# A change to a kernel

A Trainium2 kernel in Tile. Each change is traced through the code before it is run; then its result is given, and at the end why.

## The inputs

From the reference program:

~~~python
D_MODEL = 1024
BATCH = 1
SEQ = 512
DEPTH = 1
DEC_BATCH = 1
DEC_SEQ = 2048
PAST_LEN = 128
HEAD_DIM = 64
DIFF_HEADS = D_MODEL // (4 * HEAD_DIM)
DIFF_VDIM = 2 * HEAD_DIM
DIFF_WIDTH = DIFF_HEADS * DIFF_VDIM
SWA_HEADS = D_MODEL // (2 * HEAD_DIM)
SWA_KV_HEADS = SWA_HEADS // 4
SWA_GROUP = SWA_HEADS // SWA_KV_HEADS
SWA_WIDTH = SWA_HEADS * HEAD_DIM
MIX_WIDTH = DIFF_WIDTH + SWA_WIDTH
WINDOW = 128
BLOCK = 128
QBLOCK = 128
N_EXPERTS = 16
EXPERT_FF = 1024
CAPACITY_FACTOR = 2
ROPE_THETA = 10000.0
EPS = 1e-6
W_DQ = DIFF_HEADS * 2 * HEAD_DIM
W_DK = DIFF_HEADS * 2 * HEAD_DIM
W_DV = DIFF_WIDTH
W_SQ = SWA_HEADS * HEAD_DIM
W_SK = SWA_KV_HEADS * HEAD_DIM
W_SV = SWA_KV_HEADS * HEAD_DIM
IN_WIDTH = W_DQ + W_DK + W_DV + W_SQ + W_SK + W_SV
kernel_name = "hymba_diff_band_gqa_expert_choice_encoder"
_drawn_inputs = setup_inputs
def setup_inputs(seed: int = 0) -> dict:
    key = jax.random.key(seed)
    ks = jax.random.split(key, 24)
    f32 = jnp.float32
    nrm = lambda k, shape, s: jax.random.normal(k, shape, f32) * s
    gain = lambda k, shape: 1.0 + 0.05 * jax.random.normal(k, shape, f32)
    return {
        "x_prompt": nrm(ks[0], (BATCH, SEQ, D_MODEL), 1.0),
        "x_sample": nrm(ks[1], (DEC_BATCH, DEC_SEQ, D_MODEL), 1.0),
        "attn_norm": gain(ks[2], (DEPTH, D_MODEL)),
        "w_in": nrm(ks[3], (DEPTH, D_MODEL, IN_WIDTH), D_MODEL ** -0.5),
        "diff_q_norm": gain(ks[4], (DEPTH, HEAD_DIM)),
        "diff_k_norm": gain(ks[5], (DEPTH, HEAD_DIM)),
        "lambda_q1": nrm(ks[6], (DEPTH, HEAD_DIM), 0.1),
        "lambda_k1": nrm(ks[7], (DEPTH, HEAD_DIM), 0.1),
        "lambda_q2": nrm(ks[8], (DEPTH, HEAD_DIM), 0.1),
        "lambda_k2": nrm(ks[9], (DEPTH, HEAD_DIM), 0.1),
        "diff_subln": gain(ks[10], (DEPTH, DIFF_VDIM)),
        "swa_q_norm": gain(ks[11], (DEPTH, HEAD_DIM)),
        "swa_k_norm": gain(ks[12], (DEPTH, HEAD_DIM)),
        "swa_sink": nrm(ks[13], (DEPTH, SWA_HEADS), 0.5),
        "w_out": nrm(ks[14], (DEPTH, MIX_WIDTH, D_MODEL), MIX_WIDTH ** -0.5),
        "ffn_norm": gain(ks[15], (DEPTH, D_MODEL)),
        "w_router": nrm(ks[16], (DEPTH, D_MODEL, N_EXPERTS), D_MODEL ** -0.5),
        "w_gate": nrm(ks[17], (DEPTH, N_EXPERTS, D_MODEL, EXPERT_FF), D_MODEL ** -0.5),
        "w_up": nrm(ks[18], (DEPTH, N_EXPERTS, D_MODEL, EXPERT_FF), D_MODEL ** -0.5),
        "w_down": nrm(ks[19], (DEPTH, N_EXPERTS, EXPERT_FF, D_MODEL), EXPERT_FF ** -0.5),
    }
def setup_inputs(seed=0):
    import zlib
    import numpy as np
    out = dict(_drawn_inputs(seed))
    spreads = {}
    factors = {'lambda_q1': 87.24,
     'lambda_k2': 100.924,
     'swa_q_norm': 6.672,
     'swa_k_norm': 8.0,
     'swa_sink': 8.0,
     'lambda_k1': 3.313}
    for name, (base, spread) in spreads.items():
        noise = np.random.default_rng([zlib.crc32(name.encode()), seed]).standard_normal(out[name].shape)
        drawn = base * np.exp(spread * noise) if base else spread * noise
        out[name] = __import__('jax').numpy.asarray(drawn.astype(out[name].dtype))
    for name, factor in factors.items():
        out[name] = (out[name] * factor).astype(out[name].dtype)
    return out
~~~

## The kernel

This version passes the check below. Parts that the changes do not touch are left out, as marked.

~~~python
import math
from contextlib import ExitStack
import concourse.bass as bass
import concourse.tile as tile
from concourse import mybir
from concourse.masks import make_identity
F32 = mybir.dt.float32
F32R = mybir.dt.float32r
BF = mybir.dt.bfloat16
I32 = mybir.dt.int32
AF = mybir.ActivationFunctionType
OP = mybir.AluOpType
# ... lines 13 to 19 left out
NS, NP = 16, 4
NB = NS + NP
T = NB * P
HEADS = 4
# ... lines 24 to 31 left out
class Plan:
# ... lines 33 to 60 left out
    def run(s):
        n = len(s.ops)
        after = [[] for _ in range(n)]
        left = [len(o[4]) for o in s.ops]
        for i, o in enumerate(s.ops):
# ... lines 66 to 72 left out
        for _ in range(n):
# ... lines 74 to 80 left out
            t, _, i, e = best
# ... lines 82 to 92 left out
def hybrid_encoder_kernel(tc, a, out_s, out_p):
# ... lines 94 to 102 left out
    with ctx:
# ... lines 104 to 107 left out
        q_d = dram.tile([HEADS, 2, P, T], F32, name="q_d")
        k_d = dram.tile([HEADS, 2, P, T], F32, name="k_d")
# ... lines 110 to 113 left out
        n2p_d = dram.tile([NP * P, D], F32, name="n2p_d")
        rstd_all = keep.tile([P, NB], F32, name="rstd_all")
        epsx_all = keep.tile([P, NB], F32, name="epsx_all")
# ... lines 117 to 146 left out
        with ExitStack() as st:
# ... lines 148 to 241 left out
            def split_pairs(pk, q, n):
                for h in range(n):
                    nc.tensor.transpose(pk[:, h, :], q[:, h * P:(h + 1) * P], ident)
                hl = wk.tile([P, HEADS, 2, P], F32R, name="hl")
# ... lines 246 to 248 left out
            def store_pairs(dst, q, b):
                pk = ps1.tile([P, HEADS, P], F32, name="pk", tag="pk")
                hl = split_pairs(pk, q, HEADS)
# ... lines 252 to 353 left out
            def consts_1():
# ... lines 355 to 362 left out
                for i, n in enumerate(("q1", "k1", "q2", "k2")):
# ... lines 364 to 376 left out
            SQ, SV, SM, RK, RQ, M8, PS, PT, PO, BO = ({} for _ in range(10))
            for b in range(3, NB):
                end = b == NB - 1
# ... lines 380 to 399 left out
                nxt = (b + 1) % NB
# ... lines 401 to 410 left out
                if b + 2 < NB:
# ... lines 412 to 415 left out
                xr[(b + 2) % NB] = load_xr((b + 2) % NB)
                if b == NB - 3:
                    raws = [load_w(a["w_in"][3], h) for h in range(2)]
                if b == NB - 2:
# ... lines 420 to 430 left out
            sq2 = w1[:, 2 * KD * 256 + n:].rearrange("p (h r t) -> p h r t", h=HEADS, r=2)
# ... lines 432 to 436 left out
            proj(z0, X[0], wv, 512, lambda k: store_pairs(q_d, R[NB - 1, 0][0], NB - 1) if k == 7 else None)
            for k in range(KD):
                split_k(wkv, kv_raw[:, k, :], k)
            rope_b(R[NB - 1, 1])
# ... lines 441 to 455 left out
            def store_k2(b):
                pk = ps1.tile([P, HEADS, P], F32, name="pk", tag="pk")
# ... lines 458 to 469 left out
            def store_qi(b, i):
                half = [slice(r * HD, (r + 1) * HD) for r in range(2)]
                if i == 0:
                    pk = PS[b] = ps1.tile([P, HEADS, P], F32, name="pk", tag="pk")
                    for p in range(HEADS):
                        nc.tensor.transpose(pk[:, p, :], RQ[b][0][:, p * P:(p + 1) * P], ident)
                elif i == 1:
                    SQ[b] = sq2 if b % 2 else smp.tile([P, HEADS, 2, P], F32R, name="sqs", bufs=1)
# ... lines 478 to 484 left out
            def window(b):
                first, last = (0, NS - 1) if b < NS else (NS, NB - 1)
# ... lines 487 to 557 left out
            def band_o(b, g, i):
                po = PO[b, g].rearrange("p c i t -> p (c i) t")
                if i == 0:
                    o = BO[b, g] = wk.tile([P, 4, P], F32, name="bo", tag="vv" if b < NB - 1 else "t2")
# ... lines 562 to 590 left out
            def at(dt, f, *args):
                events.append((clock[0] + dt, len(events), f, args))
# ... lines 593 to 619 left out
            def band_ops(b, h):
# ... lines 621 to 638 left out
                if h % 4 == 3:
                    ops += [(40, e, d, [po], [o], r, band_o, g, i) for i, (e, d, r) in enumerate(
                        (("act", 0.55, ("vv" if b < NB - 1 else "t2", 2, o)), ("dve", 0.6, None), ("pool", 1.1, None)))]
                return ops
            def band(b):
                for h in range(8):
                    for dt, _, _, _, _, _, f, *args in band_ops(b, h):
                        at(5 * h + dt, f, b, *args)
            def drain():
                left = {(f, args) for _, _, f, args in events if f is not None}
                ops = [(40 * b + 5 * h + op[0], b, h, op) for b in range(NB - 3, NB) for h in range(8) for op in band_ops(b, h)]
                pl = Plan()
                for i, (e, d) in enumerate((("pe", 0.45), ("act", 1.0), ("dve", 1.1))):
                    pl.op(0, e, d, store_qi, NB - 1, i, w=[("q", NB - 1)])
                for _, b, h, (_, e, d, r, w, ring, f, *args) in sorted(ops, key=lambda op: op[0]):
                    if b > NB - 3 or (f, (b, *args)) in left:
# ... lines 655 to 660 left out
            store_pairs(k_d, R[NB - 1, 1][0], NB - 1)
# ... lines 662 to 665 left out
            for b in range(1, NB):
                if b + 2 < NB:
                    xr[b + 2] = load_xr(b + 2)
                if b + 1 < NB:
# ... lines 670 to 682 left out
        with ExitStack() as st:
# ... lines 684 to 707 left out
            def load_prompt(h):
                t = pp.tile([P, 6, NP * P], F32R, name="ph")
# ... lines 710 to 714 left out
                v = pp.tile([P, NP, P], F32, name="pv")
# ... lines 716 to 718 left out
            class Unit:
                small = False
                def __init__(u, n, h, i):
                    u.n, u.h, u.i, u.nb = n, h, i, NP if u.small else NS
# ... lines 723 to 818 left out
                def plan_out(u, op, v, p):
# ... lines 820 to 824 left out
                    for i, (e, d) in enumerate((("dve", 0.27), ("act", 0.3), ("dve", 0.13), ("pool", 0.5), ("dve", 0.27))):
                        op("f", e, d, u.fin, i, r=[o] if i == 0 else [], w=[f])
                    late = u.h == HEADS - 1 and u.i >= u.nb - 4
                    op("f", "pool" if late else "sp", 1.1 if late else 0.1, u.store, late, r=[f], w=[("st", u.n)])
            class Prompt(Unit):
                small = True
                def q(u):
                    u.S = pss.tile([P, 2, 512], F32, name="s", bufs=1)
                    for c in range(2):
                        u.qk(u.S[:, c], c, 0)
                def m(u):
                    u.mx = wk.tile([P, 2], F32, name="pmx")
                    nc.vector.tensor_reduce(u.mx, u.S, axis=AX, op=OP.max)
                    nc.vector.tensor_scalar(u.mx, u.mx, -SCALE, None, op0=OP.mult)
                def keys(u, c, hl, k0):
                    return prompts[u.h][0][:, c, hl]
                def values(u, kb):
                    return prompts[u.h][2][:, kb, :]
                def exp(u):
                    u.pr = [pp.tile([P, NP * P], F32, name=f"p{c}") for c in range(2)]
                    u.r = wk.tile([P, 2], F32, name="cr")
                    for c in range(2):
                        nc.scalar.activation(u.pr[c], u.S[:, c], AF.Exp, bias=u.mx[:, c:c + 1], scale=SCALE,
                                             accum_out=u.r[:, c:c + 1])
                def start(u):
                    u.q()
                    u.m()
                    at(2, u.exp)
                    at(3, u.ratio)
                    for i in range(2):
                        at(3, u.combine_p, i)
                    at(11, u.t, 0)
                    at(11, u.tc, 0)
                    at(12, u.pv, 0)
                    for i, dt in enumerate((12, 12, 14, 14, 16)):
                        at(dt, u.fin, i)
                    at(16, u.store, False)
# ... lines 862 to 874 left out
            def load_mx(b):
                tok = slice(b * P, (b + 1) * P)
                mix = mxp.tile([P, 512], F32, name="mix")
                nc.sync.dma_start(mix, do_d[tok, :])
                mixT = mxp.tile([P, 4, P], F32, name="mixT")
                nc.sync.dma_start(mixT, so_d[:, tok].rearrange("(k p) t -> p k t", p=P))
                return mix, mixT
# ... lines 882 to 887 left out
            def first_mx():
                MX[0], MX[1] = load_mx(0), load_mx(1)
                load_res(0)
            def first_t():
                MT[0] = mt_tiles()
                first["t"] = ps1.tile([P, 4, P], F32, name="cpt")
                for k in range(4):
                    nc.tensor.transpose(first["t"][:, k, :], MX[0][0][:, k * P:(k + 1) * P], ident)
            def first_split(i):
                src = first["t"] if i < 2 else MX[0][1]
# ... lines 898 to 908 left out
            H, N2, NT_, MT, MX, RT, first = ({} for _ in range(7))
# ... lines 910 to 918 left out
            stream = [(h, i) for h in range(HEADS) for i in range(NS // 4)]
# ... lines 920 to 924 left out
            late = NS * (HEADS - 1)
            for h in range(HEADS):
                for i in range(NS):
                    if h * NS + i == late + NS - 3:
                        pl.op(-1, "load", 2, first_mx, w=["mx"], r=[("st", late + j) for j in range(4)])
                        pl.op(late + NS - 4, "pe", 0.44, first_t, r=["mx"], w=["mt"], ring=("t", 1, "mt"))
                        for j, (e, d) in enumerate((("act", 0.5), ("dve", 0.6), ("act", 0.6), ("pool", 1.25))):
# ... lines 932 to 935 left out
                    if i == 3 and h + 1 < HEADS:
# ... lines 937 to 953 left out
        affp = keep.tile([P, NP, E], F32, name="affp")
        slots = keep.tile([P, NS, E], F32, name="slots")
        slotp = keep.tile([P, NP, E], F32, name="slotp")
        auxs = keep.tile([P, NS, E, 5], BF, name="auxs")
        auxp = keep.tile([P, NP, E, 5], BF, name="auxp")
# ... lines 959 to 964 left out
        affpT = tk.tile([P, NP * P], F32, name="affpT")
# ... lines 966 to 1043 left out
        for e in range(E):
            one = [((e, f), a["w_gu"][e, f]) for f in range(FC)]
            one += [((e, FC + q), a["w_dn"][e, q // 2, q % 2]) for q in range(4)]
            if e == 1:
                both = zip(one[:FC], chunks[:FC])
# ... lines 1049 to 1058 left out
        def w_split(part=None):
# ... lines 1060 to 1082 left out
        def onehot_p(x):
            x.ohp = wkE.tile([P, NP, 2 * CP], BF, name="ohp", bufs=1)
            for b in range(NP):
                nc.vector.tensor_scalar(x.ohp[:, b, :], iota_p, slotp[:, b, x.e:x.e + 1], None, op0=OP.is_equal)
        def pick(x, g0, g1):
# ... lines 1088 to 1094 left out
            for gi in range(g0, g1):
                nb = NS if gi < 2 else NP
# ... lines 1097 to 1128 left out
        with ExitStack() as st:
# ... lines 1130 to 1140 left out
                hi, lo = mt_tiles()
                pt = ps.tile([P, 4, P], F32, name="cpt")
                for k in range(4):
                    nc.tensor.transpose(pt[:, k, :], mx[0][:, k * P:(k + 1) * P], ident)
                split_w(hi[:, :4], lo[:, :4], pt)
                nc.scalar.activation(hi[:, 4:], mx[1], AF.Copy)
                nc.gpsimd.tensor_sub(lo[:, 4:], mx[1], hi[:, 4:].bitcast(F32))
                return hi, lo
            def slow(b):
                return NS <= b < NB - 1
            def split_n(b):
                src = N2[b]
                pt = ps.tile([P, KD, P], F32, name="dpt")
                for k in range(KD):
                    nc.tensor.transpose(pt[:, k, :], src[:, k * P:(k + 1) * P], ident)
                hi = wk.tile([P, KD, P], F32R, name="nth", bufs=1)
                lo = wk.tile([P, KD, P], F32R, name="ntl", bufs=1)
                split_w(hi, lo, pt)
                NT_[b] = hi, lo
            def where(b):
                return (out_s, n2s_d, b, affs) if b < NS else (out_p, n2p_d, b - NS, affp)
            def outproj(b, c):
                mh, ml = MT[b]
                cs = slice(c * 512, (c + 1) * 512)
                o = ps.tile([P, 512], F32, name="do", bufs=2)
                for k in range(KD):
                    mm3(o, mh[:, k, :], ml[:, k, :], wo[c][:, 0, k], wo[c][:, 1, k], k == 0, k == KD - 1)
                    tick(1)
                h = H[b]
                nc.vector.tensor_add(h[:, cs], o, h[:, cs])
            def norm2(b):
                out, n2d, r, aff = where(b)
                h = H[b]
                nc.sync.dma_start(out[r * P:(r + 1) * P, :], h)
                s = wk.tile([P, 3], F32, name="dst")
                n2 = tk.tile([P, D], F32, name="n2")
                nc.scalar.activation(n2, h, AF.Square, accum_out=s[:, 0:1])
                nc.vector.tensor_scalar(s[:, 1:2], s[:, 0:1], 1.0 / D, EPS, op0=OP.mult, op1=OP.add)
                pow_mhalf(s[:, 2:3], s[:, 1:2], 1)
                if slow(b):
                    nc.scalar.activation(n2, h, AF.Copy, scale=s[:, 2:3])
                    nc.gpsimd.tensor_mul(n2, n2, ffn_g)
                else:
                    nc.vector.scalar_tensor_tensor(n2, h, s[:, 2:3], ffn_g, op0=OP.mult, op1=OP.mult)
                nc.sync.dma_start(n2d[r * P:(r + 1) * P, :], n2)
                N2[b] = n2
            def router(b, pr=None):
                nh, nl = NT_[b]
                pr = small_ps() if pr is None else pr
                for j, n in enumerate((nh, nl)):
                    for k in range(KD):
                        nc.tensor.matmul(pr[:2 * E, :P], wrh[:, k].rearrange("p s e -> p (s e)"), n[:, k, :],
                                         start=(j == 0 and k == 0), stop=(j == 1 and k == KD - 1))
                lt = tk.tile([2 * E, P], F32, name="lt")
                nc.scalar.activation(lt, pr[:2 * E, :P], AF.Copy)
                RT[b] = pr, lt
            def router_2(b):
                out, n2d, r, aff = where(b)
                pr, lt = RT.pop(b)
                nc.tensor.transpose(pr[:, P:P + 2 * E], lt, ident[:2 * E, :2 * E])
                lg = tk.tile([P, E], F32, name="lg", bufs=2)
                sm = tk.tile([P, 4], F32, name="dsm", bufs=2)
                nc.vector.tensor_copy(lg, pr[:, P + E:P + 2 * E])
                nc.vector.tensor_add(lg, lg, pr[:, P:P + E])
                nc.vector.tensor_reduce(sm[:, 0:1], lg, axis=AX, op=OP.max)
                nc.vector.tensor_scalar(sm[:, 1:2], sm[:, 0:1], -1.0, None, op0=OP.mult)
                nc.scalar.activation(lg, lg, AF.Exp, bias=sm[:, 1:2], accum_out=sm[:, 2:3])
                nc.vector.reciprocal(sm[:, 3:4], sm[:, 2:3])
                nc.vector.tensor_scalar(aff[:, r, :], lg, sm[:, 3:4], None, op0=OP.mult)
                many = RT[b] = tk.tile([P, nj, E], F32, name="many", bufs=1)
                nc.vector.tensor_scalar(many, lg[:, None, :].to_broadcast([P, nj, E]), sm[:, 3:4], None, op0=OP.mult)
            def router_3(b, pt=None):
                out, n2d, r, aff = where(b)
                pt = small_ps() if pt is None else pt
                nc.tensor.transpose(pt[:Q, :P], RT.pop(b).rearrange("p j e -> p (j e)"), ident)
                nc.scalar.activation((affsT if b < NS else affpT)[:Q, r * P:(r + 1) * P], pt[:Q, :P], AF.Copy)
            bcast_row(ffn_g, a["ffn_norm"], D)
            nc.sync.dma_start(wrr, a["w_router"].rearrange("(k p) e -> p k e", p=P))
            for h in range(2):
                for k in range(4):
# ... lines 1221 to 1227 stand in the diff
                    try:
                        next(gens[0])
                    except StopIteration:
                        gens.pop(0)
# ... lines 1232 to 1248 stand in the diff
                    if slow(b - 1):
                        at(12, split_n, b - 1)
                    t = 15 if slow(b - 1) else 13
                    at(t, router, b - 1)
                    at(t + 2, router_2, b - 1)
                    if b < NS:
                        at(t + 7, router_3, b - 1)
                    if b == NS:
                        gens.append(first_sample(X[0]))
                        parts = gate_parts(affs, auxs, NS, "s")
                        at(17, router_3, b - 1)
                        at(17, slot)
                if b > NS:
                    at(1, router_3, b - 2) if b > NS + 1 else None
                    for t in SLOTS[b - NS - 1]:
                        at(t, slot)
                    at(9, next, parts, None)
                    at(14, next, parts, None)
# ... lines 1267 to 1275 stand in the diff
                    outproj(b, 0)
                if b >= 1 and not slow(b - 1):
                    split_n(b - 1)
                tick(1)
                if b + 1 < NB:
                    MT[b + 1] = split_m(MX[b + 1])
                tick(1)
                outproj(b, 1)
                norm2(b)
                if b == 1:
                    w_load()
                    w_load()
            while gens:
                slot()
        stay.close()
        pst = pool(ctx, "psT", 1, PSUM)
        def cnt_ps():
            return pst.tile([P, 512], F32, name="cnt")
        with ExitStack() as st:
            wk = wkE = pool(st, "wkE", 2)
            xp = pool(st, "xE", 2)
            ps = pool(st, "psE", 2, PSUM)
            def new_x(x):
                x.xh = xp.tile([P, KD, NT], F32R, name="xeh")
                x.xl = xp.tile([P, KD, NT], F32R, name="xel")
            def first_turn(x, q):
                if q < 4:
                    pt = ps.tile([P, 2, 2 * P], F32, name="pt0", tag=f"gu{q % 2}")
                    ks, ts = slice(2 * q, 2 * q + 2), slice(0, 2 * P)
                else:
                    pt = ps.tile([P, 4, P], F32, name="pt0", tag="dn")
                    ks, ts = slice(4 * q - 16, 4 * q - 12), slice(2 * P, NT)
                for i, k in enumerate(range(ks.start, ks.stop)):
                    for gi, (t0, n) in enumerate(groups):
                        if ts.start <= t0 < ts.stop:
                            t0 -= ts.start
                            nc.tensor.transpose(pt[:, i, t0:t0 + n], x.xes[gi][:, k * P:(k + 1) * P], ident)
                if q >= 4:
                    if q == 4:
                        x.xp = xp.tile([P, KD, 2 * CP], F32R, name="xp", bufs=1)
                        x.hp = xp.tile([P, KD, 2 * CP], F32R, name="hp", bufs=1)
                    split_w(x.xp[:, ks, :CP], x.xp[:, ks, CP:], pt[:, :, :CP])
                else:
                    split_w(x.xh[:, ks, ts], x.xl[:, ks, ts], pt)
            def turn(x, k):
                if k == 0:
                    new_x(x)
                pt = ps.tile([P, 512], F32, name="pt", bufs=1)
                for gi, (t0, n) in enumerate(groups):
                    nc.tensor.transpose(pt[:, t0:t0 + n], x.xes[gi][:, k * P:(k + 1) * P], ident)
                nc.scalar.activation(x.xh[:, k, :], pt[:, :NT], AF.Copy)
                nc.vector.tensor_sub(x.xl[:, k, :], pt[:, :NT], x.xh[:, k, :].bitcast(F32))
            def gate_up(x, f, n, mid, step):
                wh, wl = split.pop((x.e, f))
                wh = wh.rearrange("p (s k f) -> p s k f", s=2, f=P)
                wl = wl.rearrange("p (s k f) -> p s k f", s=2, f=P)
                pg = []
                for s in range(2):
                    p = ps.tile([P, 512], F32, name=f"gu{s}")
                    for k in range(KD):
                        mm3(p[:, :n], wh[:, s, k, :], wl[:, s, k, :], x.xh[:, k, :n], x.xl[:, k, :n], k == 0, k == KD - 1)
                        step()
                    pg.append(p)
                    if s == 0:
                        mid()
                hr = wk.tile([P, NT], F32, name="hr")
                nc.scalar.activation(hr[:, :n], pg[0][:, :n], AF.Silu)
                nc.vector.tensor_mul(hr[:, :n], hr[:, :n], pg[1][:, :n])
                nc.scalar.activation(x.hh[:, f, :n], hr[:, :n], AF.Copy)
                nc.vector.tensor_sub(x.hl[:, f, :], hr[:, :2 * P], x.hh[:, f, :2 * P].bitcast(F32))
                if n == NT:
                    nc.vector.tensor_sub(x.hh[:, f, NT:], hr[:, 2 * P:], x.hh[:, f, 2 * P:NT].bitcast(F32))
            def gate_up_p(x, f):
                wh, wl = (w.rearrange("p (s k f) -> p k s f", s=2, f=P) for w in split.pop((x.e, f)))
                p = ps.tile([P, 512], F32, name="dn")[:, :2 * P]
                for k in range(KD):
                    nc.tensor.matmul(p, x.xp[:, k], wh[:, k], start=(k == 0), stop=False)
                    nc.tensor.matmul(p, x.xp[:, k], wl[:, k], start=False, stop=(k == KD - 1))
                x.g = wk.tile([P, 2 * P], F32, name="gup", bufs=1)
                nc.scalar.activation(x.g, p, AF.Copy)
# ... lines 1356 to 1364 left out
            def down_p(x, half):
# ... lines 1366 to 1368 left out
                for q in range(2):
                    wh, wl = split.pop((x.e, FC + 2 * half + q))
                    for f in range(4):
                        fs = slice(f * 512, (f + 1) * 512)
                        for i, w in enumerate((wh, wl)):
                            nc.tensor.matmul(p, x.hp[:, 4 * q + f], w[:, fs], start=(q == f == i == 0), stop=(q == 1 and f == 3 and i == 1))
                    w_split()
                    w_load()
                nc.vector.tensor_scalar(x.yp[:, half * 512:(half + 1) * 512], p, x.gate[:, 2:3], None, op0=OP.mult)
            def down(x, half, ngr=3, step=lambda: None):
                ws = [split.pop((x.e, FC + 2 * half + q)) for q in range(2)]
                if half == 0:
                    x.ys = [wk.tile([P, D], F32, name=f"y{gi}", bufs=1) for gi in range(ngr)]
                for gi in range(ngr):
                    p = ps.tile([P, 512], F32, name="dn")
                    for f in range(KD):
                        wh, wl = ws[f // 4]
                        fs = slice((f % 4) * 512, (f % 4 + 1) * 512)
                        if gi < 2:
                            ts = slice(gi * P, (gi + 1) * P)
                            mm3(p, x.hh[:, f, ts], x.hl[:, f, ts], wh[:, fs], wl[:, fs], f == 0, f == KD - 1)
                        else:
                            hs = x.hh[:, f, 2 * P:]
                            nc.tensor.matmul(p, hs, wh[:, fs], start=(f == 0), stop=False)
                            nc.tensor.matmul(p, hs, wl[:, fs], start=False, stop=(f == KD - 1))
                        step()
                    if gi != 1 or ngr == 2:
                        w_split()
                        w_load()
                    nc.vector.tensor_scalar(x.ys[gi][:, half * 512:(half + 1) * 512], p, x.gate[:, gi:gi + 1], None, op0=OP.mult)
            def scatter(idx, y, out):
                nc.gpsimd.indirect_dma_start(out=out, out_offset=bass.IndirectOffsetOnAxis(ap=idx, axis=0),
                                             in_=y, in_offset=None, compute_op=OP.add)
            def scatter_s(x):
                for gi in range(2):
                    scatter(x.idx[:, gi:gi + 1], x.ys[gi], out_s)
            def scatter_p(x, y):
                for hf in range(2):
                    scatter(x.idx[:CP, 2:3], y[hf * CP:(hf + 1) * CP, :], out_p)
            def last_block(x, y):
                b = NB - 1
                hi, lo = (xp.tile([P, KD, NT], F32R, name=n)[:, :, :P] for n in ("xeh", "xel"))
                for g in range(2):
                    pt = ps.tile([P, 4, P], F32, name="pt0", tag="dn")
                    for k in range(4):
                        nc.tensor.transpose(pt[:, k, :], N2[b][:, (4 * g + k) * P:(4 * g + k + 1) * P], ident)
                    split_w(hi[:, 4 * g:4 * g + 4], lo[:, 4 * g:4 * g + 4], pt)
                NT_[b] = hi, lo
                router_3(b - 1, ps.tile([P, 512], F32, name="pt", bufs=1))
                yield
                router(b, ps.tile([P, 512], F32, name="pt", bufs=1))
                yield
                router_2(b)
                for _ in gate_parts(affp, auxp, NP, "p"):
                    pass
                router_3(b, ps.tile([P, 512], F32, name="pt", bufs=1))
                yield
                yield from choose(affp, affpT, slotp, NP, CP, "p")
                onehot_p(x)
                onehot_s(y)
                yield
                pick(x, 2, 3)
                onehot_p(y)
                yield
                pick(y, 0, 2)
                yield
                yield
                first_turn(x, 4)
                first_turn(x, 5)
                yield
                pick(y, 2, 3)
                yield
                yield
                yield
                for k in range(KD):
                    turn(y, k)
                    yield
            def new_h(x):
                x.hh = xp.tile([P, KD, NT + CP], F32R, name="hh", bufs=1)
                x.hl = xp.tile([P, KD, 2 * P], F32R, name="hl", bufs=1)
            x, y = X[:2]
# ... lines 1450 to 1456 stand in the diff
            w_load()
            w_load()
            new_h(x)
            for f in range(FC):
                for t in (4, 12):
                    at(t, next, lb, None)
                for i in range(4):
                    at(2 + 4 * i, w_split, i)
                at(15, w_load)
                gate_up(x, f, 2 * P, lambda: None, lambda: tick(1))
            for half in range(2):
                for t in range(2, 33, 5):
                    at(t, next, lb, None)
                down(x, half, 2, lambda: tick(2))
            for _ in lb:
                pass
            scatter_s(x)
            for e in range(1, E):
                x = X[e]
                y = X[e + 1] if e + 1 < E else None
                new_h(x)
                for f in range(FC):
                    def mid():
                        if y is not None and f >= 4:
                            turn(y, 2 * (f - 4))
                        w_split()
                        w_load()
                        if y is not None and f == 0:
                            onehot_s(y)
                            onehot_p(y)
                        if y is not None and f == 2:
                            pick(y, 0, 3)
                    gate_up(x, f, NT, mid, lambda: None)
                    if e == 1:
                        if f:
                            gate_up_p2(X[0], f - 1)
                        gate_up_p(X[0], f)
                    if y is not None and f >= 4:
                        turn(y, 2 * (f - 4) + 1)
                    if e == 1:
                        w_split()
                        w_load()
                for half in range(2):
                    down(x, half)
                    if e == 1:
                        if half == 0:
                            gate_up_p2(X[0], FC - 1)
                        down_p(X[0], half)
                scatter_s(x)
                scatter_p(x, x.ys[2])
                if e == 1:
                    scatter_p(X[0], X[0].yp)
_OUTS = [((NP * P, D), "float32"), ((NS * P, D), "float32")]
def _layout(inputs):
    import numpy as np
    v = {k: np.asarray(x) for k, x in inputs.items()}
    x = np.ascontiguousarray(np.concatenate([v["x_sample"][0], v["x_prompt"][0]], axis=0))
    w_in = v["w_in"][0]
    a = {"x": x}
    a["xT"] = x.reshape(NB, P, KD, P).transpose(0, 3, 2, 1)
    a["w_in"] = w_in[:, :2048].reshape(KD, P, 4, 512).transpose(2, 1, 0, 3)
    a["w_in_kv"] = w_in[:, 2048:].reshape(KD, P, 256).transpose(1, 0, 2)
    for n in ("attn_norm", "diff_q_norm", "diff_k_norm", "lambda_q1", "lambda_k1", "lambda_q2", "lambda_k2",
              "diff_subln", "swa_q_norm", "swa_k_norm", "swa_sink", "w_out", "ffn_norm", "w_router"):
        a[n] = v[n][0]
    a["attn_norm"] = a["attn_norm"].reshape(KD, P).T
    gu = np.stack([v["w_gate"][0], v["w_up"][0]], axis=0)
    a["w_gu"] = gu.reshape(2, E, KD, P, FF // P, P).transpose(1, 4, 3, 0, 2, 5).reshape(E, FF // P, P, 2048)
    a["w_dn"] = v["w_down"][0].reshape(E, 2, 4, P, 2, 512).transpose(0, 4, 1, 3, 2, 5).reshape(E, 2, 2, P, 2048)
    inv = (np.float32(1.0) / (10000.0 ** (np.arange(0, HD, 2) / HD)).astype(np.float32)).astype(np.float32)
    ang = np.arange(NS * P, dtype=np.float32)[:, None] * inv[None, :]
    ang = np.concatenate([ang, ang], axis=-1).astype(np.float64)
    sgn = np.where(np.arange(HD) < HD // 2, -1.0, 1.0)
    cs = np.stack([np.cos(ang), np.sin(ang) * sgn]).astype(np.float32)
    a["cos_sin"] = cs.reshape(2, NS, P, HD).transpose(2, 0, 1, 3)
    return {k: np.ascontiguousarray(x) for k, x in a.items()}
def kernel(**inputs):
    import numpy as np
    import concourse.bacc as bacc
    from concourse.bass_utils import run_bass_kernel_spmd
# ... lines 1537 to 1540 left out
    outs = [nc.dram_tensor(f"out_{i}_dram", s, mybir.dt.from_np(np.dtype(d)), kind="ExternalOutput").ap()
            for i, (s, d) in enumerate(_OUTS)]
# ... lines 1543 to 1547 left out
~~~

## The check

Each version is built for the chip and then run in the instruction-level simulator with its race detector on. The run must end, and the outputs must be finite and agree with the reference within bounds. A version can fail by a data race, a semaphore race, a deadlock, NaN or inf, wrong values, a read of memory that it has not written, or a refusal by the build. The simulator fills memory that was never written with NaN and refuses most reads of bytes that still belong to an earlier tile. Tile gives a tile its slot at its first write; tiles of one tag take their slots in the order in which the code first writes them, while other ready work may be reordered; a deadlock over slots is found when the kernel is built.

## Change 1, to the kernel above

~~~diff
--- before.py
+++ after.py
@@ -1221,7 +1221,7 @@
                     split_wo_h(1, h, k)
                     split_wo_l(1, h, k, nc.vector)
             split_w(wrh[:, :, 0, :], wrh[:, :, 1, :], wrr)
-            SLOTS = (2, 7, 12, 17), (4, 9, 14), (1, 6, 11, 14, 16, 17)
+            SLOTS = (4, 9, 14), (2, 7, 12), (1, 5, 10, 15, 17)
             gens = []
             def slot():
                 if gens:
@@ -1232,17 +1232,27 @@
             for h in range(2):
                 load_prompt(h)
             at(40, choose_consts)
+            def start_prompt(h, i):
+                Prompt(0, h, i).start()
+            def late_mx(b):
+                MX[b] = load_mx(b)
             for b in range(NB):
-                if b + 2 < NB:
-                    MX[b + 2] = load_mx(b + 2)
+                if b + 2 < NB - 2:
+                    late_mx(b + 2)
                 if b + 1 < NB:
                     load_res(b + 1)
                 if b == 0:
-                    for j in range(HEADS * NP):
-                        at(14 + 18 * j, lambda j=j: Prompt(0, j // NP, j % NP).start())
-                    for h in range(2, HEADS):
-                        at(72 * h - 50, load_prompt, h)
-                if b == NS + 1:
+                    units = [(h, i) for h in range(HEADS) for i in range(NP if h < 2 else 2)]
+                    for j, (h, i) in enumerate(units):
+                        t = 14 + 22 * j
+                        at(t + 3 if t % 18 in (1, 2, 3) else t, start_prompt, h, i)
+                    for h, t in ((2, 100), (3, 188)):
+                        at(t, load_prompt, h)
+                    for (h, i), t in zip(((2, 2), (3, 2), (2, 3), (3, 3)), (276, 283, 292, 301)):
+                        at(t, start_prompt, h, i)
+                    at(301, late_mx, NB - 2)
+                    at(319, late_mx, NB - 1)
+                if b == NS + 2:
                     rest.close()
                     wsp = pool(ctx, "wsE", 3, side="right")
                 if b >= 1:
@@ -1267,9 +1277,9 @@
                 if b == 2:
                     at(3, places, auxs, NS)
                     at(9, places, auxp, NP)
-                if NS < b < NB - 1:
-                    for i in range(4):
-                        at(1 + 4 * i, w_split, i)
+                if b == NS + 2:
+                    for i in range(8):
+                        at(1 + 2 * i, w_split, i % 4)
                 if b == 0:
                     tick(8)
                 else:
@@ -1450,7 +1460,8 @@
             fold = wk.tile([P, CP], F32, name="fold", bufs=1)
             nc.vector.tensor_add(fold, ident[:, :CP], ident[:, CP:])
             lb = last_block(x, y)
-            next(lb)
+            for _ in range(3):
+                next(lb)
             new_x(x)
             for q in range(4):
                 first_turn(x, q)
~~~

### Trace

1. The hunks in order.
 - `SLOTS` changes from 4, 3, 6 to 3, 3, 5 generator steps for blocks 17, 18, 19.
 - `MX[b + 2]` is loaded at the top of the block only while `b + 2 < NB - 2`. Blocks 18 and 19 go through `late_mx` at 301 and 319.
 - Prompt units start at `14 + 22 * j`, with some moved by 3, over a new list. Four units start at 276, 283, 292, 301. `load_prompt` moves to 100 and 188.
 - `rest.close()` and the pool `wsE` move from block 17 to block 18.
 - `w_split` events move to block 18 only, eight of them.
 - `last_block` is advanced three times before `new_x(x)`, touching tags `dn`, `pt`, `xeh`, `xel`.

2. `SLOTS`. Do fewer steps leave work undone? `while gens: slot()` after the loop runs the remainder. `at(9, next, parts, None)` and `at(14, next, parts, None)` are unchanged, and the cumulative step counts fall from 4, 7, 13 to 3, 6, 11. The generator therefore runs later relative to `parts`, never further ahead at block ends. This closes on those counts.

3. The clock has to be fixed before the second hunk. For b >= 1 a block is `outproj(b, 0)` with KD = 8 calls of `tick(1)`, then `tick(1)`, `tick(1)`, then `outproj(b, 1)` with 8 more, so 18 ticks. For b = 0, `tick(8)` replaces the first eight, so also 18. `norm2` and `split_n` contain no tick. Block b therefore begins at 18 * b counted from the `at` calls made in b = 0. The body of `tick` is left out; its use is consistent with firing an event when the clock reaches its time.
 The old schedule fits this. Unit 13 was (3,1), starting at 14 + 234 = 248 and storing 16 later at 264, while `MX[17]` was loaded at the top of b = 15, at 270.

4. The new unit list is h = 0: j 0 to 3; h = 1: j 4 to 7; h = 2: j 8, 9; h = 3: j 10, 11.
 First: j = 0 starts at 14, store at 30.
 Middle: j = 5 starts at 124; 124 % 18 = 16, so it is not moved, and it stores at 140.
 (3,0) is j = 10: 14 + 220 = 234; 234 % 18 = 0, unmoved, store at 250.
 (3,1) is j = 11: 14 + 242 = 256; 256 % 18 = 4, outside `(1, 2, 3)`, unmoved. `at(16, u.store, False)` puts its store at 272.

5. Who writes what `load_mx` reads? `nc.sync.dma_start(mix, do_d[tok, :])` reads all 512 columns of a token block, which is the 128 columns of each of four heads. Prompt block NS + i is filled by units (h, i) for h = 0 to 3. The body of `store` is left out, but the old margins in step 3 and the new late times agree with this.

6. Each prompt block in turn.
 - Block 16: loaded at the top of b = 14, at 252. Its last store, unit (3,0), is at 250. Ordered by two ticks.
 - Block 17: b = 15 gives b + 2 = 17 < 18, so `late_mx(17)` runs immediately, at 270. Units (0,1), (1,1) and (2,1) have stored; (2,1) is j = 9, starting at 212 and storing at 228. Unit (3,1) stores at 272, inside the second tick of `outproj(15, 0)`.
 - Block 18: (2,2) stores at 292, (3,2) at 299, load at 301. Ordered.
 - Block 19: (2,3) stores at 308, (3,3) at 317, load at 319. Ordered.

7. Can anything rescue block 17? Is the start of (3,1) perhaps earlier? 256 = 14 * 18 + 4, reached on the fourth `tick(1)` of `outproj(14, 0)`. `start` then registers `store` sixteen ticks on, and block 14 has 14 ticks left, so two fall into block 15. An off-by-one in when `tick` fires would not cover two ticks.
 Could dependency tracking order the load after the store? Dependencies are built from instructions already traced. The load is traced first, so the later store becomes a write after a read and waits for the load. The load fetches block 17's head-3 columns from `do_d` before any instruction has written them. No other unit writes those bytes, because each (h, i) occurs once in the lists.

8. Consequence. Those 128 columns of `mix` come from never-written DRAM, which the simulator fills with NaN. At b = 16, `split_m(MX[17])` transposes `mx[0]` for all four k, k = 3 included, so the bytes are consumed. The transpose is a matmul against `ident`, and the result feeds `outproj(17, …)`, `norm2` and the router.

9. `load_prompt` times. Head 2 at 100 is needed by j = 8 at 190; head 3 at 188 by j = 10 at 234. Pool `pp` is declared in left-out lines; if it has two buffers, the ring forces heads 2 and 3 to wait for heads 0 and 1. Head 0's last unit, j = 3, starts at 14 + 66 = 80, which 80 % 18 = 8 leaves alone; its last read of values comes at 12 after, 92 < 100. Head 1's last is j = 7 at 168; 168 % 18 = 6; its read is at 180 < 188. Both are ordered.

10. `rest.close()` at b = 18 falls at 324, after the last prompt store at 317, so no prompt event is left pending. `w_split` with `wsp` is now scheduled only from that block, after the pool is made.

11. `last_block` advanced three times. The first advance calls `router_3(18, …)`, whose `many` was made by `router_2(18)` at 17 ticks into b = 19. The second calls `router`; the third calls `router_2`, the gate parts and `router_3(19)`. Tag `pt` has one buffer, and each tile is read out before the next is first written. `xeh` and `xel` are still first written in the order `last_block`, x, y, and `router` in the second advance last reads the pair of `last_block`, before y's pair is first written, so two slots suffice. This closes.

12. The finding of step 6 holds on every schedule, because it is fixed by trace order: `late_mx(17)` at 270 precedes the only write of its head-3 columns at 272. Nothing earlier in the program looks faulty. The forecast is that the version fails with a read of `do_d` bytes not yet written; NaN further on would be the same fault seen later.

Verdict before the run: it reads memory that it has not written, or goes out of bounds (chance of passing: 8 in 100).

### Result

The version produced NaN or inf.

~~~text
NonfiniteError: do_d_68 has 16384 nan elements, 25%
~~~

## Trying a fix

Step 6 of the trace found this fault. One 128-by-512 block of `do_d` holds 65536 elements, and the 16384 NaN elements, 25%, match its 128 head-3 columns: `late_mx(17)` reads at 270, and unit (3,1) stores at 272. The guard `b + 2 < NB - 2` leaves block 17 out of the late loads.

~~~diff
--- before.py
+++ after.py
@@ -1238,5 +1238,5 @@
                 MX[b] = load_mx(b)
             for b in range(NB):
-                if b + 2 < NB - 2:
+                if b + 2 < NB - 3:
                     late_mx(b + 2)
                 if b + 1 < NB:
@@ -1251,4 +1251,5 @@
                     for (h, i), t in zip(((2, 2), (3, 2), (2, 3), (3, 3)), (276, 283, 292, 301)):
                         at(t, start_prompt, h, i)
+                    at(275, late_mx, NB - 3)
                     at(301, late_mx, NB - 2)
                     at(319, late_mx, NB - 1)
~~~

Block 17 is now loaded at 275, three ticks after the store of (3,1) at 272 and before `split_m(MX[17])` at about 297. Blocks 16, 18 and 19 keep their order of store before load. Loads keep their sequence, and no tile is added, so buffer pressure should not grow. The remaining risk is a fault in the moved `wsE` pool or the three early steps of `last_block` that this stop hid. Chance of passing: 82 in 100.

The patched version passed the check.

The pass confirms that the load of block 17 now follows the store of (3,1), on bytes that the program has written; the patched version was not run on a chip. The patch cures the fault and keeps the 22-tick pitch. It gives up five ticks of lead for that one load. Storing (3,1) before 270 would also mend it. The hunks passed together, so no run tested one of them alone.

## Why change 1 failed

The rule comes from the check and from program order: memory never written holds NaN, and a store traced after a load can only wait for that load, so nothing makes the load wait for data.

Before the change unit (3,1) was j = 13: 14 + 18 * 13 = 248, with its store at 264 and the load at 270. Those six ticks protected the block.

A chip would be harmed: it would mix leftover DRAM bytes into block 17 (not run).

The trace in hindsight. Steps 6 and 7 decided the case, and both hold. The check reported the NaN values themselves, where step 12 expected a refused read, with NaN as the same fault seen later; the cause is the one traced.

The result shows that the doubt of step 7 about when `tick` fires did not bring the store ahead of the load. Steps 3 and 5 rest on left-out bodies (`tick`, `store`), and step 9 on an assumed buffer count of `pp`; the 25% confirms one missing head. The patched version keeps the `last_block` hunk unchanged and passes, which agrees with step 11. The trace named no second fault, and the run showed none.

To carry over. When a change re-times events that write a DRAM buffer, compute for every block the clock of its last store and of its first load, because a load traced before the store is never made to wait for it.
